# A change to a kernel

A Trainium2 kernel in Tile. Each change is traced through the code before it is run; then its result is given, and at the end why.

## The inputs

From the reference program:

~~~python
D_MODEL = 1024
BATCH = 1
SEQ = 1024
DEPTH = 1
N_META = 16
EPS = 1e-6
D_FF = 2816
CHUNK = 64
A_DK = 128
A_DV = 128
A_HEADS = D_MODEL // A_DV
A_CONV = 4
A_WK = A_HEADS * A_DK
A_WV = A_HEADS * A_DV
B_N = 64
B_HEADS = D_MODEL // B_N
B_W = B_HEADS * B_N
W_LORA = 64
AA_LORA = 64
G_LORA = 160
B_GN_EPS = B_N * 1e-5
B_COLS = 3 * B_W + W_LORA + AA_LORA + G_LORA
IN_SIZES = (A_WK, A_WK, A_WV, A_WV, A_HEADS, A_HEADS, B_COLS, D_MODEL, D_MODEL)
IN_TOTAL = sum(IN_SIZES)
kernel_name = "meta_macaron_deltanet_rwkv7_hybrid"
_drawn_inputs = setup_inputs
def setup_inputs(seed: int = 0) -> dict:
    key = jax.random.key(seed)
    ks = jax.random.split(key, 32)
    f32 = jnp.float32
    def nrm(k, shape, scale):
        return jax.random.normal(k, shape, f32) * scale
    def gain(k, shape):
        return 1.0 + 0.02 * jax.random.normal(k, shape, f32)
    dt = jnp.exp(jax.random.uniform(ks[8], (DEPTH, A_HEADS), f32, np.log(1e-3), np.log(1e-1)))
    return {
        "x": nrm(ks[0], (BATCH, SEQ, D_MODEL), 1.0),
        "meta_tokens": nrm(ks[1], (N_META, D_MODEL), 1.0),
        "ffn1_norm": gain(ks[2], (DEPTH, D_MODEL)),
        "ffn1_w_gu": nrm(ks[3], (DEPTH, D_MODEL, 2 * D_FF), D_MODEL ** -0.5),
        "ffn1_w_down": nrm(ks[4], (DEPTH, D_FF, D_MODEL), D_FF ** -0.5),
        "mix_norm": gain(ks[5], (DEPTH, D_MODEL)),
        "w_in": nrm(ks[6], (DEPTH, D_MODEL, IN_TOTAL), D_MODEL ** -0.5),
        "a_conv_w": nrm(ks[7], (DEPTH, A_CONV, 2 * A_WK + A_WV), A_CONV ** -0.5),
        "a_log_rate": jnp.log(jax.random.uniform(ks[9], (DEPTH, A_HEADS), f32, 1.0, 16.0)),
        "a_dt_bias": dt + jnp.log(-jnp.expm1(-dt)),
        "a_out_norm": gain(ks[10], (DEPTH, A_DV)),
        "b_shift_mu": jax.random.uniform(ks[11], (DEPTH, B_COLS), f32, 0.0, 1.0),
        "b_w0": jax.random.uniform(ks[12], (DEPTH, B_W), f32, -6.5, -1.5),
        "b_w_up": nrm(ks[13], (DEPTH, W_LORA, B_W), 0.5 * W_LORA ** -0.5),
        "b_a0": nrm(ks[14], (DEPTH, B_W), 0.1),
        "b_a_up": nrm(ks[15], (DEPTH, AA_LORA, B_W), AA_LORA ** -0.5),
        "b_g_up": nrm(ks[16], (DEPTH, G_LORA, B_W), G_LORA ** -0.5),
        "b_k_k": 0.85 + 0.05 * jax.random.normal(ks[17], (DEPTH, B_W), f32),
        "b_k_a": 1.0 + 0.05 * jax.random.normal(ks[18], (DEPTH, B_W), f32),
        "b_r_k": nrm(ks[19], (DEPTH, B_HEADS, B_N), 0.1),
        "b_ln_gain": gain(ks[20], (DEPTH, B_W)),
        "b_ln_bias": nrm(ks[21], (DEPTH, B_W), 0.02),
        "w_out": nrm(ks[22], (DEPTH, D_MODEL, D_MODEL), D_MODEL ** -0.5),
        "ffn2_norm": gain(ks[23], (DEPTH, D_MODEL)),
        "ffn2_w_gu": nrm(ks[24], (DEPTH, D_MODEL, 2 * D_FF), D_MODEL ** -0.5),
        "ffn2_w_down": nrm(ks[25], (DEPTH, D_FF, D_MODEL), D_FF ** -0.5),
        "final_norm": gain(ks[26], (D_MODEL,)),
    }
def setup_inputs(seed=0):
    import zlib
    import numpy as np
    out = dict(_drawn_inputs(seed))
    spreads = {}
    factors = {'ffn1_norm': 5.68,
     'mix_norm': 3.77,
     'a_out_norm': 30.28,
     'b_w_up': 8.0,
     'b_a0': 6.094,
     'b_k_k': 151.496,
     'b_k_a': 4.226,
     'b_ln_gain': 200.0,
     'b_ln_bias': 200.0,
     'ffn2_norm': 23.717,
     'final_norm': 22.074}
    for name, (base, spread) in spreads.items():
        noise = np.random.default_rng([zlib.crc32(name.encode()), seed]).standard_normal(out[name].shape)
        drawn = base * np.exp(spread * noise) if base else spread * noise
        out[name] = __import__('jax').numpy.asarray(drawn.astype(out[name].dtype))
    for name, factor in factors.items():
        out[name] = (out[name] * factor).astype(out[name].dtype)
    return out
~~~

## The kernel

This version passes the check below. Parts that the changes do not touch are left out, as marked.

~~~python
import math
from contextlib import ExitStack
import numpy as np
import concourse.bass as bass
import concourse.tile as tile
from concourse import mybir
F32 = mybir.dt.float32
F32R = mybir.dt.float32r
AF = mybir.ActivationFunctionType
ALU = mybir.AluOpType
P = 128
D = 1024
KD = D // P
# ... lines 14 to 17 left out
NF = DFF // P
SEGS = [(512, 528, 16), (0, 512, 0)]
ROW = lambda n: -(-n // 64) * 64
FULL = 512
CB = 64
NCB = FULL // CB
# ... lines 24 to 28 left out
HS = (slice(0, 64), slice(64, 128))
EO = (slice(0, NCB, 2), slice(1, NCB, 2))
CDEC = math.exp(-0.5)
EPS = 1e-6
NJ = 8
# ... lines 34 to 36 left out
HK = KD // 2
HF = NF // 2
CHUNKS = ((0, 6), (6, 5))
FORMS = ("t4", "t1", "t2", "b22", "b11", "t3", "b21")
ADDS = ((2,), (1, 3), (1, 2, 3), (1,), (0, 1, 2, 3), (2, 3), (0,))
LAST = len(FORMS) - 1
# ... lines 43 to 92 left out
def build(tc, nc, a):
    ctx = ExitStack()
    with ctx:
# ... lines 96 to 98 left out
        pad = ctx.enter_context(tc.tile_pool(name="pad", bufs=1, side="right"))
        nc.vector.memset(pad.tile([P, 24], F32, name="pad"), 0.0)
        const = ctx.enter_context(tc.tile_pool(name="const", bufs=1))
        wp = ctx.enter_context(tc.tile_pool(name="wp", bufs=2))
        dram = ctx.enter_context(tc.tile_pool(name="dram", bufs=1, space=bass.MemoryType.DRAM))
        g.mmctx = ctx.enter_context(ExitStack())
# ... lines 105 to 119 left out
        hdr = [dram.tile([KD, P, sn], F32, name=f"hdr{s}") for s, (_, sn, _) in enumerate(SEGS)]
        mdr = [dram.tile([NJ, P, FULL], F32, name=f"mdr{s}") for s in range(2)]
        g.hdr, g.mdr = hdr, mdr
        g.sdr = dram.tile([NJ, P, P + CB], F32, name="sdr")
        g.gdr = [dram.tile([NJ, FULL], F32, name=f"gdr{s}") for s in range(2)]
        g.rdr = dram.tile([P, FULL], F32, name="rdr")
        g.h2dr = dram.tile([KD, P, FULL], F32, name="h2dr")
        g.h3dr = dram.tile([KD, P, FULL], F32, name="h3dr")
        g.frm = dram.tile([len(FORMS), HF, P, T // 2], F32, name="frm")
# ... lines 129 to 132 left out
def split(g, src, hi, lo, eng=None, hi_eng=None):
    if hi_eng:
        hi_eng.tensor_copy(hi, src)
    else:
        g.nc.scalar.activation(hi, src, AF.Copy)
    (eng or g.nc.vector).tensor_tensor(lo, src, hi.bitcast(F32), op=ALU.subtract)
LORA = (56, 57, 58)
USES = {"segment": LORA, "new_b": (48, 40, 32), "new_a": (8, 0, 16), "gates": (24, 59, 67)}
def schedule():
    last = 2 * NJ - 1
# ... lines 143 to 145 left out
    for it in range(last + 1):
        order = {NJ - 2: BEFORE_SWITCH, NJ - 1: SWITCH, last - 1: LAST_BUT_ONE, last: FINAL}.get(it, REGULAR)
        for act in order.split():
            if act == "segment":
                yield act, 1
            else:
                yield act.rstrip("+"), it + act.count("+")
FIRST = "decay new_b tokens new_a decay+ operands inverses new_b+ new_a+"
REGULAR = "merge_blocks transitions operands+ inverses+ chains gates finish decay++ new_b++ new_a++"
BEFORE_SWITCH = "merge_blocks transitions operands+ inverses+ chains gates finish banks gates+ segment decay++ new_b++ tokens++ new_a++"
SWITCH = "merge_blocks transitions operands+ inverses+ chains finish decay++ new_b++ new_a++"
LAST_BUT_ONE = "merge_blocks transitions operands+ inverses+ chains gates finish"
FINAL = "gates merge_blocks transitions chains fill finish"
def weight_order():
    def down_order(n):
        for r in range(len(FORMS)):
            for m in range(HK):
                for k0, kk in CHUNKS:
                    yield f"wdn{n}", (r, m, k0), kk
    def tiles(cts, j=0):
# ... lines 166 to 170 left out
    for _ in range(2):
# ... lines 172 to 175 left out
def in_turn(g, out, src):
    with ExitStack() as behind:
        if g.turn:
            behind.enter_context(g.tc.issue_after(g.turn.ins))
        g.turn = g.nc.sync.dma_start(out, src)
def block(g, name, m, i, j, k0=0, kk=HF):
    return g.a[name][m + HK * i][:, HF * j + k0 : HF * j + k0 + kk]
def down_weights(g, name, raw, r, m, k0, kk):
# ... lines 184 to 190 left out
    if r == LAST:
# ... lines 192 to 195 left out
def fetchw(g):
# ... lines 197 to 210 left out
    if down and idx[0] == LAST and g.held:
# ... lines 212 to 228 left out
def main_banks(g, w, n, banks=6):
    g.mmctx.close()
    g.mmw = w
    pool = lambda name, bufs: g.mmctx.enter_context(
        g.tc.tile_pool(name=name, bufs=bufs, space=bass.MemoryType.PSUM, reuse_waits="tile"))
    g.mm = pool("mm", n)
    g.mx = pool("mx", banks - n * w)
# ... lines 236 to 247 left out
class Rms:
# ... lines 249 to 262 left out
    def finish(self, out, last=None):
        g, nc = self.g, self.g.nc
        ts = [self.acc] + ([] if last is None else [self.square(last)])
        for c0, cn in halves(self.n):
# ... lines 267 to 284 left out
    ps = [g.mx.tile([P, 512], F32, name="nps", tag="mx")[:, :cn] for _, cn in halves(n)]
# ... lines 286 to 288 left out
        for p, (c0, cn) in zip(ps, halves(n)):
            nc.tensor.matmul(p, lhsT=g.C("ones"), rhs=t[:, c0 : c0 + cn], start=k == 0, stop=k == KD - 1)
    rs = ga_tile(g, n, "nrs")
    for p, (c0, cn) in zip(ps, halves(n)):
# ... lines 293 to 350 left out
def quarters(g, which, p, gu, sums=None, slot=0):
# ... lines 352 to 368 left out
    sums = sums or nc.gpsimd
    sums.tensor_tensor(a22, a21, a22, op=ALU.add)
    sums.tensor_tensor(a21, a11, a21, op=ALU.subtract)
    sums.tensor_tensor(a11, a22, a11, op=ALU.subtract)
    sums.tensor_tensor(a12, a12, a11, op=ALU.subtract)
# ... lines 374 to 381 left out
def gate_up(g, which, n, w, b):
# ... lines 383 to 385 left out
        ps = mm_tile(g, "pg", n)
        for c0, cn in halves(n):
# ... lines 388 to 404 left out
        ps = mm_tile(g, "pg", n)
        for c0, cn in halves(n):
# ... lines 407 to 419 left out
    def mul(x, y, p, form=None):
# ... lines 421 to 463 left out
    for i, (p, gu) in enumerate(units):
# ... lines 465 to 493 left out
        add(c21, c21, product(l["22"], b["t4"]))
# ... lines 495 to 497 left out
        else:
            mul(c21, g21, p, "b21")
            if p < HF - 1:
                sub(g21, c21, g22, p, "t4")
# ... lines 502 to 507 left out
class Hidden:
    def __init__(self, g, n, pools, which):
        self.g, self.n, self.pools, self.loads, self.at = g, n, pools, [], {}
        self.name = f"wdn{which}"
        self.order = [(r, p) for r in range(len(FORMS)) for p in range(HF)]
        self.slots, self.even, self.odd = [], [], []
    def places(self, *names):
        got = []
        for x in names:
            t = self.pools[x].tile([P, HK, 2, ROW(self.n)], F32R, name="form", tag=f"b{x}", bufs=1)
            got += [t[:, i, :, : self.n] for i in range(HK)]
        return got
    def ahead(self):
        g = self.g
        g.wcount, g.turn, g.held, g.direct = 0, None, [], self.direct
        sums = lambda m: g.nc.sync.dma_start(g.wsum[:, m], block(g, self.name, m, 1, 1))
        self.even += self.places("11", "21")
        self.slots = self.even[:]
        self.load(8, 0)
# ... lines 527 to 533 left out
        self.slots = self.even[:HF]
        self.load(HF, 0)
# ... lines 536 to 541 left out
        self.split(HF - 1)
        for m in (2, 3):
            sums(m)
        yield
    def direct(self, src):
        rp, t = self.loads[HF - 1]
        split(self.g, src, t[:, 0, :], t[:, 1, :])
        self.at[rp] = t
    def arrange(self, spare, last):
        e, o = self.even, self.odd
        self.slots = e[:HF] + (o[:HF] + e[:HF]) * 2 + o[:HF] + o[HF:] + [spare] + last
    def load(self, upto, done):
        while len(self.loads) < min(upto, len(self.slots)):
            i = len(self.loads)
            rp, t = self.order[i], self.slots[i]
            if max([-9] + [r for (r, _), o in self.loads if o is t]) >= done:
                break
            if i != HF - 1:
                in_turn(self.g, t[:, 1, :].bitcast(F32), self.g.frm[rp][:, : self.n])
            self.loads.append((rp, t))
# ... lines 562 to 566 left out
    def step(self, r, m):
        self.load(HF * (r + 1) + ((0, 4, 8, 11) if r else (3, 6, 9, 11))[m], r - (m == 0))
        self.split(HF * (r + 1) + (0, 0, 4, 8)[m])
def down(g, hs, which, n, hidden, hooks):
    nc = g.nc
    def product(r, m, ws, parts):
        pd = mm_tile(g, "pd", n)
        for (k0, kk), w in zip(CHUNKS, ws):
            wd = w(k0)
            for c0, cn in parts:
                for k in range(k0, k0 + kk):
                    x = hidden.at[r, k]
                    for i, (u, v) in enumerate(((0, 0), (0, 1), (1, 0))):
                        nc.tensor.matmul(pd[:, c0 : c0 + cn], lhsT=wd[:, u, k - k0, :], rhs=x[:, v, c0 : c0 + cn],
                                         start=k + i == 0, stop=k == HF - 1 and i == 2)
        c0 = parts[0][0]
        cn = sum(x for _, x in parts)
        for o in ADDS[r]:
            t0 = o % 2 * n + c0
            hv = hs[m + o // 2 * HK][:, t0 : t0 + cn]
            nc.vector.scalar_tensor_tensor(hv, pd[:, c0 : c0 + cn], 0.5, hv, op0=ALU.mult, op1=ALU.add)
    for r in range(len(FORMS)):
        cols = halves(n)
        kept = {}
        for m in range(HK):
            hidden.step(r, m)
            def w(k0):
                kept[m, k0] = loadw(g, f"wdn{which}", r, m, k0)
                if k0:
                    hooks.before(r, m)
                return kept[m, k0]
            product(r, m, (w, w), cols[-1:] if r == LAST else cols)
            hooks.after(r, m, 0)
        if r == LAST and len(cols) > 1:
            for m in range(HK):
# ... lines 602 to 605 left out
                hooks.after(r, m, 1)
def residuals(r, m, load):
    if r == 0:
        if m == 0:
            load(HK, 0)
# ... lines 611 to 617 left out
    more = second_half(g, hs, gname, n, b)
# ... lines 619 to 630 left out
def ffn1(g):
    tc, nc = g.tc, g.nc
    n = T // 2
    with ExitStack() as ctx:
        right = ExitStack()
        early = ExitStack()
        pools = {}
        for names, pool in ((("11", "21", "t2"), early.enter_context(
                tc.tile_pool(name="f1a", bufs=1, side="right", reuse_waits="tile"))),
                (("t3", "22", "t4", "t1"), ctx.enter_context(tc.tile_pool(name="f1b", bufs=1, reuse_waits="tile")))):
            pools.update({x: pool for x in names})
        b = {x: p.tile([P, HK, 2, ROW(n)], F32R, name=f"b{x}", tag=f"b{x}", bufs=1)[:, :, :, :n]
             for x, p in pools.items()}
        b["12"] = b["t4"]
        g.wx = right.enter_context(tc.tile_pool(name="wx", bufs=1, side="right", reuse_waits="tile"))
        g.ga = right.enter_context(tc.tile_pool(name="ga", bufs=1, side="right", reuse_waits="tile"))
        with tc.tile_pool(name="f1n", bufs=1, reuse_waits="tile") as sp:
# ... lines 648 to 665 left out
        hidden = Hidden(g, n, pools, 1)
        wp = ctx.enter_context(tc.tile_pool(name="ws", bufs=1, reuse_waits="tile"))
        g.wsum = wp.tile([P, HK, HF, P], F32, name="wsum", tag="wsum", bufs=1)
        with tc.tile_pool(name="gs", bufs=1, reuse_waits="tile") as sp:
            gu.send((hidden.ahead(), sp))
        right.close()
        xctx = ExitStack()
        sp = ctx.enter_context(tc.tile_pool(name="f1", bufs=1, reuse_waits="tile"))
        hs = {k: sp.tile([P, T], F32, name=f"h{k}") for k in (3, 7, 2, 6, 5, 1, 0, 4)}
        spare = sp.tile([P, 2, ROW(n)], F32R, name="form")[:, :, :n]
        hidden.odd = hidden.places("t3", "22", "t4", "t1")
        hidden.arrange(spare, [])
        g.wthird = ctx.enter_context(tc.tile_pool(name="wd", bufs=1, reuse_waits="tile"))
        hooks = K()
        def residual(k, half):
            sl = slice(half * n, half * n + n)
            in_turn(g, hs[k][:, sl], g.a["hT"][k][:, sl])
        hooks.before = lambda r, m: residuals(r, m, residual)
        def before_last():
            early.close()
            t = wp.tile([P, 5, 2, ROW(n)], F32R, name="form", tag="wsum", bufs=1)
            hidden.slots += [t[:, i, :, :n] for i in range(5)]
            hidden.load(len(hidden.slots), LAST)
            for x in ("t3", "22"):
                t = pools[x].tile([P, 3, 2, CHUNKS[0][1], P], F32R, name="w", tag=f"b{x}", bufs=1)
                g.held += [t[:, i] for i in range(3)]
            g.upctx = ExitStack()
            cp = g.upctx.enter_context(tc.tile_pool(name="ckp", bufs=1, side="right", reuse_waits="tile"))
            g.ck = cp.tile([P, NSB - P + 32], F32, name="ck")[:, : NSB - P]
            in_turn(g, g.ck, g.a["ck"][:, P:NSB])
            g.up = g.upctx.enter_context(tc.tile_pool(name="up", bufs=1, side="right", reuse_waits="tile"))
            g.un = xctx.enter_context(tc.tile_pool(name="un", bufs=1, side="right", reuse_waits="tile"))
            with ExitStack() as after:
                for x in g.silus:
                    after.enter_context(tc.issue_after(x.ins))
                nc.scalar.preload_act_table_set("natural_log_exp_and_others")
            hooks.rms = [Rms(g, lambda: g.un.tile([P, 528], F32, name="nsq", tag="nsq", bufs=4), n,
                             add_on=nc.gpsimd if s else None) for s, (_, n, _) in enumerate(SEGS)]
            hooks.todo = []
            for s in range(2):
                for k in range(HK, KD):
                    squares(s, k)
        def squares(s, k):
            t0, sn, _ = SEGS[s]
            hooks.rms[s].add(hs[k][:, t0 : t0 + sn])
            nc.sync.dma_start(g.hdr[s][k], hs[k][:, t0 : t0 + sn])
        def after(r, m, s):
            if r < LAST:
                if r == LAST - 1 and m == HK - 1:
# ... lines 715 to 717 left out
            if m == HK - 1:
                rs = g.un.tile([P, 528], F32, name="nrs", tag="nrs", bufs=2)
                hooks.rms[s].finish(rs)
                if s == 0:
                    g.u = []
                    hooks.todo = [(k, rs) for k in range(KD)]
                else:
                    nc.sync.dma_start(g.rdr, rs[:, :FULL])
            for k, rs in hooks.todo[: 2 * s]:
                t = g.un.tile([P, 528], F32, name="nt", tag="nt", bufs=2)
                nc.vector.scalar_tensor_tensor(t, hs[k][:, SEGS[0][0] :], g.V("gm", k), rs, op0=ALU.mult, op1=ALU.mult)
                g.u.append(u_tile(g, t, nc.gpsimd if k % 2 else None))
            del hooks.todo[: 2 * s]
        hooks.after = after
        down(g, hs, 1, n, hidden, hooks)
        xctx.close()
def ffn2(g):
    tc, nc = g.tc, g.nc
    n = FULL
    main_banks(g, 1, 6, 8)
    with ExitStack() as ctx:
        right = ExitStack()
        bp = ctx.enter_context(tc.tile_pool(name="f2b", bufs=1, reuse_waits="tile"))
        pools = {x: bp for x in ("11", "21")}
        b = {x: bp.tile([P, HK, 2, n], F32R, name=f"b{x}", tag=f"b{x}", bufs=1) for x in pools}
        g.ga = ctx.enter_context(tc.tile_pool(name="ga", bufs=1, reuse_waits="tile"))
        with tc.tile_pool(name="f2n", bufs=1, reuse_waits="tile") as sp:
# ... lines 745 to 748 left out
            for _ in first_half(g, hs, "g2", n, b, False):
# ... lines 750 to 753 left out
            cp = ctx.enter_context(tc.tile_pool(name="f2c", bufs=1, side="right", reuse_waits="tile"))
            pools.update({x: cp for x in ("t2", "t3", "22", "t4", "t1")})
            b.update({x: cp.tile([P, HK, 2, n], F32R, name=f"b{x}", tag=f"b{x}", bufs=1) for x in pools if x not in b})
            g.wx = right.enter_context(tc.tile_pool(name="wx", bufs=1, side="right", reuse_waits="tile"))
            b["12"] = b["t4"]
# ... lines 759 to 766 left out
        hidden = Hidden(g, n, pools, 2)
        wp = ctx.enter_context(tc.tile_pool(name="ws", bufs=1, reuse_waits="tile"))
        g.wsum = wp.tile([P, HK, HF, P], F32, name="wsum", tag="wsum", bufs=1)
        with tc.tile_pool(name="gs", bufs=1, reuse_waits="tile") as sp:
            gu.send((hidden.ahead(), sp))
        right.close()
        sp = ctx.enter_context(tc.tile_pool(name="f2", bufs=1, reuse_waits="tile"))
        hs = {k: sp.tile([P, SEQ], F32, name=f"hh{k}") for k in (3, 7, 2, 6, 5, 1, 0, 4)}
        g.wthird = ctx.enter_context(tc.tile_pool(name="wd", bufs=1, reuse_waits="tile"))
        hidden.odd = hidden.places("t3", "22", "t4", "t1")
        e = hidden.even
        hidden.arrange(e[HF], e[4:9])
        hooks = K()
        hooks.rows = {}
        def residual(k, half):
            in_turn(g, hs[k][:, half * n : half * n + n], (g.h2dr, g.h3dr)[half][k])
        hooks.before = lambda r, m: residuals(r, m, residual)
        fp = ctx.enter_context(tc.tile_pool(name="fp", bufs=1, reuse_waits="tile"))
        def final_tiles(s):
            new = lambda pool, tag, m: pool.tile([P, m, n], F32, name="fin", tag=tag, bufs=1)
            if s:
# ... lines 788 to 791 left out
            hooks.rows[s] = rows[3], rows[4:]
# ... lines 793 to 796 left out
        def after(r, m, _):
            if r == LAST - 1 and m == HK - 1:
# ... lines 799 to 802 left out
                hooks.sum, blk = final_tiles(0), block(0)
                for k in range(HK, KD):
                    hooks.sum.add(blk(k))
            elif r == LAST:
                if m < HK - 1:
                    hooks.sum.add(block(0)(m))
                else:
                    final(0, hooks.sum, block(0)(m))
        def final(s, rms, last):
            blk = block(s)
            rs, rows = hooks.rows[s]
            rms.finish(rs, last)
# ... lines 815 to 819 left out
                else:
                    nc.vector.scalar_tensor_tensor(o, blk(k), g.V("gf", k), rs, op0=ALU.mult, op1=ALU.mult)
                (nc.sync if k % 2 else nc.scalar).dma_start(g.a["out"][k][:, s * n : (s + 1) * n], o)
        hooks.after = after
        down(g, hs, 2, n, hidden, hooks)
def middle(g):
    tc, nc = g.tc, g.nc
    g.mmctx.close()
    with ExitStack() as ctx:
        g.ch = ctx.enter_context(tc.tile_pool(name="ch", bufs=2, space=bass.MemoryType.PSUM, reuse_waits="tile"))
        ctx.callback(g.mmctx.close)
        ep = lambda name, bufs=1: ctx.enter_context(tc.tile_pool(name=name, bufs=bufs, reuse_waits="tile"))
        g.ms = ep("ms")
        g.st = ep("st")
        ms = g.ms
        g.carB = ms.tile([P, 27], F32, name="carB")
        g.carA = ms.tile([P, 24, 3], F32, name="carA")
        g.nrate = ms.tile([P, 1], F32, name="nrate")
        nc.scalar.activation(g.nrate[64:72], g.V("lr")[64:72], AF.Exp)
        nc.vector.tensor_scalar(g.nrate[64:72], g.nrate[64:72], -1.0, None, op0=ALU.mult)
        g.Y = [ms.tile([P, NT, P], F32, name=f"Y{i}") for i in range(2)]
        g.XA = ms.tile([CB, NCA, 2, 2, 16], F32, name="XA")
        g.Ub = ms.tile([115, 32, 32], F32, name="Ub")
        g.mt = ms.tile([P, NCB, P], F32, name="mt")
# ... lines 844 to 854 left out
        g.sums = {}
# ... lines 856 to 859 left out
        for act, it in schedule():
# ... lines 861 to 864 left out
            elif act == "decay":
                steps[it] = decay(g, it)
            else:
                ACTIONS[act](g, steps[it])
def fill(g, q):
    nc = g.nc
    def add(m):
        ho = tmp_tile(g, "ho")[:, :FULL]
# ... lines 873 to 878 left out
    return g.st.tile([P, w], F32, name=name, tag="tmp", bufs=NTMP)
def ch3(ap, c):
    return ap.rearrange("p (a b) -> p a b", b=c)
# ... lines 882 to 898 left out
def u_tile(g, src, eng=None):
    n = src.shape[-1]
    uk = g.up.tile([P, 2, ROW(528)], F32R, name="uk", tag="uk", bufs=8)[:, :, 528 - n : 528]
    split(g, src, uk[:, 0, :], uk[:, 1, :], eng)
    return uk
# ... lines 904 to 914 left out
        ps = mm_tile(g, "pwo")
        mm3(g, ps, w, KD, lambda k: (mg[k][:, 0, :FULL], mg[k][:, 1, :FULL]))
        g.nc.vector.tensor_tensor(ho, ps, ho, op=ALU.add)
# ... lines 918 to 921 left out
    ps = mm_tile(g, "pp", n, FULL // 2 + c.off)
    for c0, cn in halves(n, FULL // 2 + c.off):
# ... lines 924 to 928 left out
    ps = proj(g, c, ct)
# ... lines 930 to 980 left out
def tokens(g, q):
# ... lines 982 to 984 left out
    ps = g.mx.tile([P, 512], F32, name="tkp", tag="mx")
# ... lines 986 to 992 left out
    if c.s == 0:
        tkm = g.st.tile([16, 24], F32, name="tkm", tag="tkm")
        ps = g.mx.tile([P, 512], F32, name="tkp2", tag="mx")
# ... lines 996 to 1003 left out
def colsum(g, ps, w, hi, lo):
    for i, x in enumerate((hi, lo)):
        g.nc.tensor.matmul(ps, lhsT=g.sums[w], rhs=x, start=i == 0, stop=i == 1)
# ... lines 1007 to 1009 left out
def colsum_rsqrt(g, w, src, sq, out, n, scale, eps, pre=1.0, bias=None, pool="mx"):
# ... lines 1011 to 1015 left out
    for c0, cn in halves(n):
        ps = getattr(g, pool).tile([P, 512], F32, name="cs", tag=pool)
        colsum(g, ps[:, :cn], w, hi[:, c0 : c0 + cn], lo[:, c0 : c0 + cn])
        nc.scalar.activation(out[:, c0 : c0 + cn], ps[:, :cn], AF.Ln, bias=eps, scale=scale)
# ... lines 1020 to 1023 left out
def tok(i, h):
    return h ^ (i & 1)
def key(i, h):
    return 1 - tok(i, h)
def run(g, pool, name, *kinds):
    ps, out, used = {}, [], [0, 0]
    for f in kinds:
        ds = [f(i, 0)[2] ^ f(i, 0)[3] for i in range(2)]
        at = []
        for d in ds:
            if d not in ps:
                ps[d] = pool.tile([P, 512], F32, name=name, tag=pool.name)
            at.append(used[d])
            used[d] += NCB // 2 * CB
        for i in range(NCB):
            e, c0 = ds[i & 1], at[i & 1] + i // 2 * CB
            for h in range(2):
                l, r, src, dst = f(i, h)
                assert src ^ dst == e
                g.nc.tensor.matmul(ps[e][HS[dst], c0 : c0 + CB], lhsT=l, rhs=r, start=True, stop=True)
        out.append([(ch3(ps[d][:, c0 : c0 + NCB // 2 * CB], CB), cs) for d, c0, cs in zip(ds, at, EO)])
    return out
def decay(g, it):
    nc, st, V = g.nc, g.st, g.V
    c = g.seg
    q = K()
    q.c, q.it, q.j, q.s, q.n, q.off = c, it, it % NJ, c.s, c.n, c.off
    j, n, off = q.j, c.n, c.off
    meta = q.s == 0
    fs = slice(off, off + FULL)
    tmp = lambda name, w=528: tmp_tile(g, name, w)
# ... lines 1055 to 1057 left out
    nc.scalar.activation(up[:, 0:2, :], raw, AF.Copy)
    for i, sl in enumerate(HS):
        nc.vector.tensor_tensor(up[sl, 2 + i, :], raw[sl, i, :], up[sl, i, :].bitcast(F32), op=ALU.subtract)
    Ls, sw, av = tmp("Ls"), tmp("sw"), tmp("av")
    for c0, cn in halves(n):
        pw = g.mx.tile([P, 512], F32, name="pw", tag="mx")
        cs = slice(c0, c0 + cn)
        nc.tensor.matmul(pw[:, :cn], lhsT=up[:, 0, :], rhs=c.ws[:, cs], start=True, stop=False)
        nc.tensor.matmul(pw[:, :cn], lhsT=up[:, 2, :], rhs=c.ws[:, cs], start=False, stop=True)
        nc.scalar.activation(sw[:, c0 : c0 + cn], pw[:, :cn], AF.Exp, scale=-1.0, bias=V("w0", j))
        pa = g.mx.tile([P, 512], F32, name="pa", tag="mx")
        nc.tensor.matmul(pa[:, :cn], lhsT=up[:, 1, :], rhs=c.as_[:, cs], start=True, stop=False)
        nc.tensor.matmul(pa[:, :cn], lhsT=up[:, 3, :], rhs=c.as_[:, cs], start=False, stop=True)
        nc.scalar.activation(av[:, c0 : c0 + cn], pa[:, :cn], AF.Exp, scale=-1.0, bias=V("a0", j))
# ... lines 1072 to 1078 left out
    ELx = tmp("ELx", 520).rearrange("p (c t) -> p c t", t=CB + 1)
    nc.gpsimd.memset(ELx[:, :, 0:1], 1.0)
    nc.scalar.activation(ELx[:, :, 1:], ch3(Ls[:, fs], CB), AF.Exp, scale=-CDEC)
    gam = q.gam = st.tile([P, NCB], F32, name="gam", tag="gam", bufs=2)
    nc.gpsimd.tensor_copy(gam.unsqueeze(2), ELx[:, :, CB : CB + 1])
# ... lines 1084 to 1089 left out
def new_b(g, q):
    nc, st, V, c, j, n, off, it = g.nc, g.st, g.V, q.c, q.j, q.n, q.off, q.it
    meta = q.s == 0
    fs = slice(off, off + FULL)
# ... lines 1094 to 1096 left out
    Vs = q.Vs = st.tile([P, NCB, CB], F32, name="Vs", tag="Vs", bufs=2)
    k = shifted(g, c, 40 + j, 8 + j, "kB")
    for ps, cs in run(g, g.mx, "vbp", lambda i, h: (v[HS[h], off + i * CB : off + (i + 1) * CB],
                                                    g.C("cmat")[HS[h], HS[h]], h, key(i, h)))[0]:
        nc.scalar.activation(Vs[:, cs], ps, AF.Copy)
    if meta:
        ps = g.mx.tile([P, 512], F32, name="vbm", tag="mx")
# ... lines 1104 to 1113 left out
    BK = q.BK = st.tile([P, NCB, 2, CB], F32, name="BK", tag="BK")
# ... lines 1115 to 1117 left out
    AR = q.AR = st.tile([P, NCB, 2, CB], F32, name="AR", tag="AR", bufs=2)
# ... lines 1119 to 1127 left out
    ps = g.mx.tile([P, 512], F32, name="bon", tag="mx")
# ... lines 1129 to 1132 left out
def new_a(g, q):
    nc, st, V, c, j, n, off = g.nc, g.st, g.V, q.c, q.j, q.n, q.off
# ... lines 1135 to 1139 left out
        ps = proj(g, c, ct)
# ... lines 1141 to 1161 left out
    ps = g.mx.tile([P, 512], F32, name="vap", tag="mx")
    for i in range(NCA):
        nc.tensor.transpose(ps[:, i * P : (i + 1) * P], acc[:, off + i * CA : off + (i + 1) * CA], g.C("ident"))
# ... lines 1165 to 1167 left out
        ps = g.mx.tile([P, 512], F32, name="vmp", tag="mx")
        nc.tensor.matmul(ps[:16, 0:P], lhsT=acc[:, 0:16], rhs=g.C("ident"), start=True, stop=True)
        nc.scalar.activation(vkm[:, 0, :], ps[:16, 0:P], AF.Copy)
def operands(g, q):
    nc, st, V, c, j, n, off = g.nc, g.st, g.V, q.c, q.j, q.n, q.off
# ... lines 1173 to 1175 left out
    kq, AR, BK = q.kq, q.AR, q.BK
    LT = q.LT = st.tile([P, NCB, 2, P], F32, name="LT", tag="LT", bufs=2)
    for c4 in range(0, NCB, 4):
        ps = [g.mx.tile([P, 512], F32, name="grb", tag="mx") for _ in range(2)]
# ... lines 1180 to 1190 left out
        ps = g.mx.tile([P, 512], F32, name="gbm", tag="mx")
# ... lines 1192 to 1196 left out
    E = ch3(tmp("E", 512), CA)
    kts = st.tile([P, NCA], F32, name="kts", tag="kts")
    gp = tmp("gp", FULL)
    nc.sync.dma_start(gp, g.gdr[q.s][j].unsqueeze(0).to_broadcast([P, FULL]))
    gpv = ch3(gp, CA)
# ... lines 1202 to 1206 left out
    nc.vector.tensor_tensor(kts.unsqueeze(2), gpv[:, :, CA - 1 : CA], gcol, op=ALU.subtract)
# ... lines 1208 to 1211 left out
    nc.gpsimd.tensor_copy(egl.unsqueeze(2), ch3(eg, CA)[:, :, CA - 1 : CA])
    attn = q.attn = st.tile([P, NCA, CA], F32, name="attn", tag="attn", bufs=2)
    UA = q.UA = st.tile([P, NCA, CA], F32, name="UA", tag="UA", bufs=1)
    for b in range(2):
        ps = g.mx.tile([P, 512], F32, name="gra", tag="mx")
# ... lines 1217 to 1226 left out
    if meta:
        gm = g.mx.tile([P, 512], F32, name="gm", tag="mx")
        selh = g.C("ident")[64:72, 64 + j : 65 + j].to_broadcast([8, P])
# ... lines 1230 to 1237 left out
        gm2 = g.mx.tile([P, 512], F32, name="gm2", tag="mx")
# ... lines 1239 to 1242 left out
    BKt = q.BKt = st.tile([P, NCB, 2, CB], F32, name="BKt", tag="BKt")
    ident = g.C("ident")
    ps = [g.mx.tile([P, 512], F32, name="bkt", tag="mx") for _ in range(2)]
    for i in range(NCB):
        for d in range(2):
            for h in range(2):
                nc.tensor.matmul(ps[d][HS[h ^ d], i * CB : (i + 1) * CB], lhsT=BK[HS[h], i, d ^ (i & 1)],
                                 rhs=ident[HS[h], HS[h]], start=True, stop=True)
    for d in range(2):
        nc.scalar.activation(BKt[:, :, d], ch3(ps[d], CB), AF.Copy)
    Vs = q.Vs
    at = q.at = st.tile([P, NCB, CB], F32, name="at", tag="at")
    yb = q.yb = st.tile([P, FULL], F32, name="yb", tag="yb", bufs=2)
    def vr(i, h):
        k = key(i, h)
        return Vs[HS[k], i], LT[HS[k], i, 1 - (i & 1), CB:], k, h
    pa, pr = run(g, g.mx, "vp", lambda i, h: (AR[HS[h], i, 0, :], ident[HS[h], HS[h]], h, tok(i, h)), vr)
    for ps, cs in pa:
        nc.scalar.activation(at[:, cs], ps, AF.Copy)
    for ps, cs in pr:
        nc.scalar.activation(ch3(yb, CB)[:, cs], ps, AF.Copy)
    if meta:
        btm = q.btm = st.tile([64, P], F32, name="btm", tag="btm", bufs=2)
        ps = g.mx.tile([P, 512], F32, name="btp", tag="mx")
        nc.tensor.matmul(ps[:64, 0:P], lhsT=g.bkm, rhs=g.C("ident"), start=True, stop=True)
        nc.scalar.activation(btm, ps[:64, 0:P], AF.Copy)
    ktl = q.ktl = st.tile([P, NCA, P], F32, name="ktl", tag="ktl", bufs=2)
    ps = g.mx.tile([P, 512], F32, name="ktp", tag="mx")
    for i in range(NCA):
        nc.tensor.transpose(ps[:, i * P : (i + 1) * P], kq[:, 0, off + i * CA : off + (i + 1) * CA], g.C("ident"))
    nc.vector.tensor_tensor(ktl, ch3(ps, P), kts.unsqueeze(2).to_broadcast([P, NCA, P]), op=ALU.mult)
    if meta:
        vkm = q.vkm
        ps = g.mx.tile([P, 512], F32, name="vmp", tag="mx")
        nc.tensor.matmul(ps[:16, 0:P], lhsT=kq[:, 0, 0:16], rhs=g.C("ident"), start=True, stop=True)
        nc.scalar.activation(vkm[:, 1, :], ps[:16, 0:P], AF.Identity, scale=em[:, 1, 0:1])
    nc.vector.tensor_tensor(kq[:, :, fs], kq[:, :, fs], eg.unsqueeze(1).to_broadcast([P, 2, FULL]), op=ALU.mult)
    SA = q.SA = st.tile([P, P], F32, name="SA", tag="SA", bufs=2)
    SB = q.SB = st.tile([P, CB], F32, name="SB", tag="SB", bufs=2)
# ... lines 1282 to 1284 left out
def inverse_inputs(g, q):
# ... lines 1286 to 1288 left out
    for b in range(4):
        sl, lo = slice(32 * b, 32 * b + 32), 32 * (b % 2)
        for e, cs in enumerate(EO):
            nc.sync.dma_start(sv[b][:, cs], q.LT[sl, cs, e, lo : lo + 32])
    for b in range(4):
        sl = slice(32 * b, 32 * b + 32)
        nc.sync.dma_start(sv[b][:, NCB:], q.UA[sl, :, 32 * b : 32 * b + 32])
# ... lines 1296 to 1303 left out
def inverses(g, q):
    nc, st = g.nc, g.st
# ... lines 1306 to 1318 left out
    for i in range(31):
        nt, ncc = 31 - i, i // 2 + 1
# ... lines 1321 to 1329 left out
    Y, XA = g.Y[q.it % 2], g.XA
# ... lines 1331 to 1333 left out
    for b in (1, 3, 0, 2):
        sl = slice(32 * b, 32 * b + 32)
        nc.sync.dma_start(Y[sl, :, 32 * b : 32 * b + 32], yv[b])
        if b < 2:
            nc.gpsimd.tensor_copy(XA[sl, :, b, :, :], Xc[sl, NCB:])
# ... lines 1339 to 1343 left out
def merge_blocks(g, q):
    nc, st = g.nc, g.st
    LT, UA, Xc, XA = q.LT, q.UA, q.Xc, g.XA
# ... lines 1347 to 1349 left out
    ps = g.ch.tile([P, 512], F32, name="iv1", tag="ch")
    for t in range(NT):
        for o in (0, 64):
            u12 = LT[o : o + 32, t, t & 1, 32:64] if t < NCB else UA[o : o + 32, t - NCB, o + 32 : o + 64]
            nc.tensor.matmul(ps[o + 32 : o + 64, t * 32 : t * 32 + 32], lhsT=u12, rhs=nat(Xc[o : o + 32, t]),
                             start=True, stop=True)
    for o in (0, 64):
        nc.scalar.activation(T1[o + 32 : o + 64], ch3(ps[o + 32 : o + 64, 0:384], 32), AF.Copy)
    ps2 = g.ch.tile([P, 512], F32, name="iv2", tag="ch")
# ... lines 1359 to 1363 left out
    for i in range(NCA):
        nc.tensor.matmul(ps2[32:64, i * 32 : i * 32 + 32], lhsT=Y[32:64, NCB + i, 32:64], rhs=T1[32:64, NCB + i],
                         start=True, stop=True)
    nc.scalar.activation(Y[0:32, :, 32:64], ch3(ps2[0:32, 0:384], 32), AF.Copy)
    nc.vector.tensor_copy(Y[64:96, :, 96:128], ch3(ps2[64:96, 0:384], 32))
    nc.vector.tensor_copy(XA[32:64, :, 0, :, :], ps2[32:64, 0 : NCA * 32].rearrange("p (t c r) -> p t r c", r=2, c=16))
    ps3 = g.ch.tile([P, 512], F32, name="iv3", tag="ch")
# ... lines 1371 to 1374 left out
    nc.scalar.activation(T64[64:128], ch3(ps3[64:128, 0:256], 64), AF.Copy)
    ps4 = g.ch.tile([P, 512], F32, name="iv4", tag="ch")
    for i in range(NCA):
        nc.tensor.matmul(ps4[0:64, i * 64 : i * 64 + 64], lhsT=T64[64:128, i], rhs=Y[64:128, NCB + i, 64:128],
                         start=True, stop=True)
    nc.vector.tensor_copy(Y[0:64, NCB:, 64:128], ch3(ps4[0:64, 0:256], 64))
def transitions(g, q):
    nc, st = g.nc, g.st
    Y = g.Y[q.it % 2]
    AR, LT, BKt, Vs, yb = q.AR, q.LT, q.BKt, q.Vs, ch3(q.yb, CB)
    vbk = q.vbk = st.tile([P, NCB, CB], F32, name="vbk", tag="vbk")
    xa, xv = (st.tile([P, NCB, CB], F32, name=x, tag=x) for x in ("xa", "xv"))
    vka = q.at
    def solved(r):
        def f(i, h):
            t = tok(i, h)
            return Y[HS[t], i, HS[t]], r[HS[t], i], t, t
        return f
    def by_tok(l, r):
        def f(i, h):
            t = tok(i, h)
            return l(HS[t], i), r(HS[t], i), t, h
        return f
    def va(i, h):
        k = key(i, h)
        return LT[HS[k], i, 1 - (i & 1), :CB], Vs[HS[k], i], k, 1 - k
    def vb(i, h):
        k = key(i, h)
        return BKt[HS[k], i, 1 - (i & 1)], Vs[HS[k], i], k, h
    px, pv = run(g, g.ch, "xp", solved(q.at), va)
    for ps, cs in pv:
        nc.scalar.activation(vka[:, cs], ps, AF.Copy)
    for ps, cs in px:
        nc.scalar.activation(xa[:, cs], ps, AF.Copy)
    for ps, cs in run(g, g.ch, "xp", solved(vka))[0]:
        nc.scalar.activation(xv[:, cs], ps, AF.Copy)
    for ps, cs in run(g, g.ch, "vp", vb)[0]:
        nc.scalar.activation(vbk[:, cs], ps, AF.Copy)
    bt = lambda r, i: BKt[r, i, i & 1]
    br = lambda r, i: LT[r, i, i & 1, CB:]
    pm, pr = run(g, g.ch, "mp", by_tok(lambda r, i: xa[r, i], bt), by_tok(lambda r, i: xa[r, i], br))
    for ps, cs in pm:
        for hp in HS:
            nc.vector.tensor_tensor(g.mt[hp, cs, hp], ps[hp], g.C("ident")[hp, hp].unsqueeze(1).to_broadcast([CB, NCB // 2, CB]),
                                    op=ALU.add)
    for ps, cs in pr:
        nc.vector.tensor_tensor(AR[:, cs, 1, :], ps, AR[:, cs, 1, :], op=ALU.add)
    pn, py = run(g, g.ch, "np", by_tok(bt, lambda r, i: xv[r, i]), by_tok(lambda r, i: xv[r, i], br))
    for ps, cs in pn:
        nc.vector.tensor_tensor(vbk[:, cs], ps, vbk[:, cs], op=ALU.add)
    nc.vector.tensor_tensor(vbk, vbk, q.gam.unsqueeze(2).to_broadcast([P, NCB, CB]), op=ALU.mult)
    for ps, cs in py:
        nc.vector.tensor_tensor(yb[:, cs], ps, yb[:, cs], op=ALU.add)
def chains(g, q):
    nc, st, c, j = g.nc, g.st, q.c, q.j
    meta = q.s == 0
    Y = g.Y[q.it % 2]
    S, SB = q.SA, q.SB
    Va, ktl, attn, egl = q.Va, q.ktl, q.attn, q.egl
    kqg = q.kq[:, :, q.off : q.off + FULL]
    hs = lambda h: slice(64 * h, 64 * h + 64)
    pt = lambda name: g.ch.tile([P, 512], F32, name=name, tag="ch")
    if meta:
        ym, ltm, uvm = q.ym, q.ltm, g.uvm[q.it % 2]
        ps = pt("bm1")
# ... lines 1440 to 1443 left out
        ps = pt("bm2")
        for h in range(2):
            nc.tensor.matmul(ps[32:48, hs(h)], lhsT=ym[32:48, h, :], rhs=rhm[32:48, hs(h)], start=True, stop=True)
        nc.scalar.activation(uvm[32:48, :], ps[32:48, :P], AF.Copy)
        ps = pt("bm3")
# ... lines 1449 to 1452 left out
        ps = pt("am1")
# ... lines 1454 to 1456 left out
        ps = pt("am2")
# ... lines 1458 to 1460 left out
    def chunk_a(i):
        csl = slice(i * CA, (i + 1) * CA)
        p1 = pt("p1")
# ... lines 1464 to 1468 left out
        p2 = pt("p2")
        m = nc.tensor.matmul(p2[:, :P], lhsT=Y[:, NCB + i, :], rhs=rh, start=True, stop=True)
# ... lines 1471 to 1474 left out
        pq = pt("pq")
        nc.tensor.matmul(pq[:, :CA], lhsT=S, rhs=kqg[:, 1, csl], start=True, stop=False)
        nc.tensor.matmul(pq[:, :CA], lhsT=vn, rhs=attn[:, i, :], start=False, stop=True)
        p3 = pt("p3")
        nc.tensor.matmul(p3[:, :P], lhsT=ktl[:, i, :], rhs=vn, start=True, stop=True)
        nc.vector.scalar_tensor_tensor(S, S, egl[:, i : i + 1], p3[:, :P], op0=ALU.mult, op1=ALU.add)
        nc.scalar.activation(oa[:, csl], pq[:, :CA], AF.Copy)
    SBs = st.tile([P, NCB + 1, CB], F32, name="SBs", tag="SBs")
    nc.gpsimd.tensor_copy(SBs[:, 0], SB)
    def chunk_b(i):
        ps = pt("b1")
        nc.tensor.matmul(ps[:, :CB], lhsT=g.mt[:, i], rhs=SBs[:, i], start=True, stop=True)
        nc.vector.scalar_tensor_tensor(SBs[:, i + 1], ps[:, :CB], q.gam[:, i : i + 1], q.vbk[:, i],
                                       op0=ALU.mult, op1=ALU.add)
    for i in range(NCA):
        chunk_a(i)
    ps = pt("bq")
    for i in range(NCB):
        for hp in HS:
            nc.tensor.matmul(ps[hp, i * CB : (i + 1) * CB], lhsT=SBs[hp, i], rhs=q.AR[hp, i, 1, :],
                             start=True, stop=True)
    nc.vector.tensor_tensor(q.yb, ps, q.yb, op=ALU.add)
    if meta:
        nc.sync.dma_start(g.sdr[j][:, :P], S)
        nc.sync.dma_start(g.sdr[j][:, P:], SBs[:, NCB])
def gates(g, q):
    nc, st, c, j = g.nc, g.st, q.c, q.j
    raw = st.tile([P, 2, P], F32, name="ugr", tag="upr")
    nc.sync.dma_start(raw, g.a["upg"][j])
    up = st.tile([P, 3, P], F32R, name="ug", tag="ug")
    split(g, raw[:, 0, :], up[:, 0, :], up[:, 1, :])
    nc.scalar.activation(up[:, 2, :], raw[:, 1, :], AF.Copy)
# ... lines 1507 to 1509 left out
    zg = q.zg = st.tile([P, FULL], F32, name="zg", tag="zg")
# ... lines 1511 to 1513 left out
    gs = st.tile([P, FULL], F32, name="gs", tag="ro")
# ... lines 1515 to 1517 left out
    gg = q.gg = st.tile([P, FULL], F32, name="gg", tag="gg")
    sigm(nc, gg, pgb, scale=-1.0)
    ps = mm_tile(g, "gat")
    for i, (l, r) in enumerate(((up[:, 0, :], c.gd[:, 0, :]), (up[:, 0, :], c.gd[:, 1, :]),
                                (up[:, 1, :], c.gd[:, 0, :]), (up[:, 2, :], c.g3))):
        nc.tensor.matmul(ps, lhsT=l, rhs=r, start=i == 0, stop=i == 3)
    nc.vector.tensor_tensor(gg, ps, gg, op=ALU.mult)
def finish(g, q):
    nc, st, V, j = g.nc, g.st, g.V, q.j
    oa, yb, zg, gg = q.oa, q.yb, q.zg, q.gg
    sq = q.Va.rearrange("p c m -> p (c m)")
    ro = st.tile([P, FULL], F32, name="ro", tag="ro")
    colsum_rsqrt(g, "ones", oa, sq, ro, FULL, 1.0 / P, V("eps"), pool="ch")
    nc.vector.tensor_tensor(oa, oa, ro, op=ALU.mult)
    nc.vector.scalar_tensor_tensor(oa, oa, V("aog"), zg, op0=ALU.mult, op1=ALU.mult)
    sq = q.AR[:, 0:4].rearrange("p c y m -> p (c y m)")
    rg = st.tile([P, FULL], F32, name="rg", tag="ro")
    colsum_rsqrt(g, "bd", yb, sq, rg, FULL, 1.0 / 64, V("gneps"), pool="ch")
    nc.vector.scalar_tensor_tensor(yb, yb, V("lng", j), rg, op0=ALU.mult, op1=ALU.mult)
    nc.vector.scalar_tensor_tensor(yb, yb, V("lnb", j), q.bv, op0=ALU.add, op1=ALU.add)
    nc.vector.tensor_tensor(yb, yb, gg, op=ALU.mult)
    nc.vector.tensor_tensor(yb, yb, oa, op=ALU.add)
    if q.it + 1 < 2 * NJ:
        nc.sync.dma_start(g.mdr[q.s][j], yb)
    else:
        g.mg.append(u_tile(g, yb))
ACTIONS = {"new_b": new_b, "tokens": tokens, "new_a": new_a, "operands": operands, "inverses": inverses, "merge_blocks": merge_blocks, "transitions": transitions,
           "chains": chains,
           "gates": gates, "finish": finish, "fill": fill}
def layout(inp):
    f = lambda n: np.asarray(inp[n])
    A = np.ascontiguousarray
    out = {}
    x = f("x")[0]
    h = np.concatenate([x[FULL:], f("meta_tokens"), x[:FULL]], 0)
# ... lines 1553 to 1620 left out
~~~

## The check

Each version is built for the chip and then run in the instruction-level simulator with its race detector on. The run must end, and the outputs must be finite and agree with the reference within bounds. A version can fail by a data race, a semaphore race, a deadlock, NaN or inf, wrong values, a read of memory that it has not written, or a refusal by the build. The simulator fills memory that was never written with NaN and refuses most reads of bytes that still belong to an earlier tile. Tile gives a tile its slot at its first write; tiles of one tag take their slots in the order in which the code first writes them, while other ready work may be reordered; a deadlock over slots is found when the kernel is built.

## Change 1, to the kernel above

~~~diff
--- before.py
+++ after.py
@@ -1043,6 +1043,16 @@
                 g.nc.tensor.matmul(ps[e][HS[dst], c0 : c0 + CB], lhsT=l, rhs=r, start=True, stop=True)
         out.append([(ch3(ps[d][:, c0 : c0 + NCB // 2 * CB], CB), cs) for d, c0, cs in zip(ds, at, EO)])
     return out
+def run_sums(g, pool, name, *terms):
+    ps = [pool.tile([P, 512], F32, name=name, tag=pool.name)[:, : NCB // 2 * CB] for _ in range(2)]
+    for n, f in enumerate(terms):
+        for i in range(NCB):
+            c0 = i // 2 * CB
+            for h in range(2):
+                l, r, _, dst = f(i, h)
+                g.nc.tensor.matmul(ps[i & 1][HS[dst], c0 : c0 + CB], lhsT=l, rhs=r,
+                                   start=n == 0 and i < 2, stop=n == len(terms) - 1)
+    return [(ch3(p, CB), cs) for p, cs in zip(ps, EO)]
 def decay(g, it):
     nc, st, V = g.nc, g.st, g.V
     c = g.seg
@@ -1250,17 +1260,10 @@
                                  rhs=ident[HS[h], HS[h]], start=True, stop=True)
     for d in range(2):
         nc.scalar.activation(BKt[:, :, d], ch3(ps[d], CB), AF.Copy)
-    Vs = q.Vs
     at = q.at = st.tile([P, NCB, CB], F32, name="at", tag="at")
-    yb = q.yb = st.tile([P, FULL], F32, name="yb", tag="yb", bufs=2)
-    def vr(i, h):
-        k = key(i, h)
-        return Vs[HS[k], i], LT[HS[k], i, 1 - (i & 1), CB:], k, h
-    pa, pr = run(g, g.mx, "vp", lambda i, h: (AR[HS[h], i, 0, :], ident[HS[h], HS[h]], h, tok(i, h)), vr)
+    pa, = run(g, g.mx, "vp", lambda i, h: (AR[HS[h], i, 0, :], ident[HS[h], HS[h]], h, tok(i, h)))
     for ps, cs in pa:
         nc.scalar.activation(at[:, cs], ps, AF.Copy)
-    for ps, cs in pr:
-        nc.scalar.activation(ch3(yb, CB)[:, cs], ps, AF.Copy)
     if meta:
         btm = q.btm = st.tile([64, P], F32, name="btm", tag="btm", bufs=2)
         ps = g.mx.tile([P, 512], F32, name="btp", tag="mx")
@@ -1381,9 +1384,10 @@
 def transitions(g, q):
     nc, st = g.nc, g.st
     Y = g.Y[q.it % 2]
-    AR, LT, BKt, Vs, yb = q.AR, q.LT, q.BKt, q.Vs, ch3(q.yb, CB)
+    AR, LT, BKt, Vs = q.AR, q.LT, q.BKt, q.Vs
     vbk = q.vbk = st.tile([P, NCB, CB], F32, name="vbk", tag="vbk")
     xa, xv = (st.tile([P, NCB, CB], F32, name=x, tag=x) for x in ("xa", "xv"))
+    q.xv = xv
     vka = q.at
     def solved(r):
         def f(i, h):
@@ -1408,8 +1412,6 @@
         nc.scalar.activation(xa[:, cs], ps, AF.Copy)
     for ps, cs in run(g, g.ch, "xp", solved(vka))[0]:
         nc.scalar.activation(xv[:, cs], ps, AF.Copy)
-    for ps, cs in run(g, g.ch, "vp", vb)[0]:
-        nc.scalar.activation(vbk[:, cs], ps, AF.Copy)
     bt = lambda r, i: BKt[r, i, i & 1]
     br = lambda r, i: LT[r, i, i & 1, CB:]
     pm, pr = run(g, g.ch, "mp", by_tok(lambda r, i: xa[r, i], bt), by_tok(lambda r, i: xa[r, i], br))
@@ -1419,12 +1421,8 @@
                                     op=ALU.add)
     for ps, cs in pr:
         nc.vector.tensor_tensor(AR[:, cs, 1, :], ps, AR[:, cs, 1, :], op=ALU.add)
-    pn, py = run(g, g.ch, "np", by_tok(bt, lambda r, i: xv[r, i]), by_tok(lambda r, i: xv[r, i], br))
-    for ps, cs in pn:
-        nc.vector.tensor_tensor(vbk[:, cs], ps, vbk[:, cs], op=ALU.add)
-    nc.vector.tensor_tensor(vbk, vbk, q.gam.unsqueeze(2).to_broadcast([P, NCB, CB]), op=ALU.mult)
-    for ps, cs in py:
-        nc.vector.tensor_tensor(yb[:, cs], ps, yb[:, cs], op=ALU.add)
+    for ps, cs in run_sums(g, g.ch, "np", vb, by_tok(bt, lambda r, i: xv[r, i])):
+        nc.vector.tensor_tensor(vbk[:, cs], ps, q.gam[:, cs].unsqueeze(2).to_broadcast([P, NCB // 2, CB]), op=ALU.mult)
 def chains(g, q):
     nc, st, c, j = g.nc, g.st, q.c, q.j
     meta = q.s == 0
@@ -1488,12 +1486,17 @@
                                        op0=ALU.mult, op1=ALU.add)
     for i in range(NCA):
         chunk_a(i)
-    ps = pt("bq")
-    for i in range(NCB):
-        for hp in HS:
-            nc.tensor.matmul(ps[hp, i * CB : (i + 1) * CB], lhsT=SBs[hp, i], rhs=q.AR[hp, i, 1, :],
-                             start=True, stop=True)
-    nc.vector.tensor_tensor(q.yb, ps, q.yb, op=ALU.add)
+    yb = q.yb = st.tile([P, FULL], F32, name="yb", tag="yb")
+    def from_values(i, h):
+        k = key(i, h)
+        return q.Vs[HS[k], i], q.LT[HS[k], i, 1 - (i & 1), CB:], k, h
+    def from_solved(i, h):
+        t = tok(i, h)
+        return q.xv[HS[t], i], q.LT[HS[t], i, i & 1, CB:], t, h
+    def from_state(i, h):
+        return SBs[HS[h], i], q.AR[HS[h], i, 1, :], h, h
+    for ps, cs in run_sums(g, g.ch, "bq", from_values, from_solved, from_state):
+        nc.scalar.activation(ch3(yb, CB)[:, cs], ps, AF.Copy)
     if meta:
         nc.sync.dma_start(g.sdr[j][:, :P], S)
         nc.sync.dma_start(g.sdr[j][:, P:], SBs[:, NCB])
~~~

### Trace

1. The hunks, in order.
 - New `run_sums`: two PSUM tiles of `pool`, chosen by `i & 1`. Each term adds 16 matmuls with `start=n == 0 and i < 2`.
 - `operands`: the `vr` product, its copy into `yb`, and the `yb` tile (bufs=2) leave. `run` keeps one kind.
 - `transitions`: `yb` leaves and `q.xv = xv` is added. The separate `vb` product leaves. The `np` pair and its additions become `run_sums(vb, by_tok(bt, xv))` followed by one multiply with `gam` per bank. The `py` product leaves.
 - `chains`: `yb` is made here in tag "yb" with the pool's default bufs. Three terms `from_values`, `from_solved`, `from_state` go through `run_sums` in `ch`, then ScalarE copies to `yb`.

2. Algebra of `vbk`. Before: copy of vb, plus pn, times `gam`. After: the PSUM sum times `q.gam[:, cs]`. With `EO[0] = slice(0, 8, 2)` the slice has 4 chunks, matching `ch3(p, CB)` of 256 columns. The shapes are [128, 4, 64] on all three operands. One PSUM input on VectorE and an fp32 SBUF output are legal.

3. Algebra of `yb`. Before: vr + py + bq. `from_values` has the operands of `vr`, `from_solved` those of `by_tok(xv, br)`, and `from_state` those of the old "bq" loop. `q.AR[..., 1, :]` is updated in `transitions` before `chains`, as before. The same three terms are summed.

4. Do the written-bits work out? Bank 0, n=0: i=0 h=0 writes partitions 0-63, columns 0-63 with start, and h=1 writes partitions 64-127 with start. The PSUM page of the Trainium skill says that start clears the whole bank on the quadrants written, so all four quadrants of bank 0 are clear apart from the columns just written. For i=2, 4, 6, start is False on columns 64, 128, 192: bits clear, so overwrite. Bank 1 repeats this with i=1, then 3, 5, 7. For n=1, i=0, start is False and the bits are set, so it adds. i=7 in the last term lands at columns 192-255 and adds. For all terms dst is `h`, so both halves are covered. By the written bits, the values are right if the matmuls execute in program order.

5. Lifetimes. `Vs` has bufs=2; `new_b++` for it+2 follows `chains` of it in REGULAR, so the extra reader in `chains` precedes the slot's next first write. `LT` has bufs=2 and `operands+` for it+1 uses the other slot; it+2 comes one round later. `xv` is single and next written by `transitions` of it+1, after `chains` of it. `BKt` is single; its last reader stays in `transitions`, while `operands+` follows it. No slot cycle appears.

6. `yb` with one slot: first write in `chains`, last use in `finish` (the DMA to `g.mdr`, or `u_tile` at the end). Every schedule string puts `finish` of it before `chains` of it+1. The slot release makes the next write wait. Whether any left-out line of `operands` reads `q.yb` cannot be told; the printed remainder does not.

7. `g.ch` has bufs=2 and `run_sums` takes both slots. Its writes start with i=0 (tile 0) and i=1 (tile 1), and each is released by its evacuation. In `transitions`, `run` for mp had two tiles whose readers do not need the np tiles. This closes.

8. Which rows of the array feed each bank and quadrant? The old `run` picks the bank by `f(i, 0)[2] ^ f(i, 0)[3]` and has `assert src ^ dst == e`. Thus within a bank each output half always comes from one row half. `run_sums` drops `src` (`l, r, _, dst`) and picks the bank by `i & 1`.
 - `vb`, i even, bank 0: src = key(i,h) = 1-h, dst = h. Row half 1 feeds partitions 0-63 and row half 0 feeds partitions 64-127.
 - `by_tok(bt, xv)`, i even, bank 0: src = tok = h, dst = h. Row half 0 feeds partitions 0-63.
 - i odd, bank 1: `vb` has src = h; `by_tok` has src = 1-h. Again the two terms differ.
 
 The second term therefore writes the same bytes of the same bank and quadrants from the other row tile.

9. Same count in `chains`. Bank 0: values src=1-h, solved src=h, state src=h. Bank 1: values src=h, solved src=1-h, state src=h. Bank 0 changes row tile once, bank 1 twice.

10. Does anything order the two row tiles? Around the first boundary: n=0, i=6, h=0 is row half 1 to bank 0, partitions 0-63. Then come i=6 h=1, i=7 h=0, i=7 h=1, and n=1, i=0, h=0 is row half 0 to bank 0, partitions 0-63. All are TensorE instructions with no other engine's read in between, so no semaphore wait separates them. The PSUM page of the Trainium skill says that different row tiles cannot access one PSUM bank at the same time, that software has to synchronise them, and that two such writes into one bank × quadrant raise a collision. Tile gives two TensorE instructions queue order only, which is enough except across row tiles.

11. Could the queue order suffice? The TensorE page of the Trainium skill says matmuls start and complete in program order, but also that tiles in distinct row groups run concurrently with starts about 4 ns apart. A 64-column matmul takes longer than that, and only three matmuls stand between the two accesses. In-order completion of a pair does not keep their write streams apart. The intervening matmuls on the same row half may space them physically, but no wait expresses it. The accumulation order itself does not add a wait either.

12. Did the old code meet this? `run` by its assert did not. The `BKt` loop uses `HS[h ^ d]` in bank d, so src^dst = d there. The old "bq" used `hp` to `hp`. All kept one row half per bank half; the new helper is the first to mix them.

13. Weighing. By the written bits the values hold, and lifetimes, shapes and slots hold. The row-tile mix recurs in every `transitions` and `chains`, on every schedule, first in the np sum of the first iteration. The forecast is a PSUM bank conflict reported as a race. The remaining doubt is whether the detector counts the spacing of the in-order queue as order.

Verdict before the run: it fails with a data race (chance of passing: 24 in 100).

### Result

The version failed with a data race.

~~~text
PsumBankConflict: PSUM bank conflict (core 0): PE WRITE(np_9412) and the earlier PE WRITE(np_9412) both use PSUM bank 1, partitions 0-31, and nothing orders them: the earlier instruction is PE instruction #6867 and engine PE is only synchronized with PE instructions through #6823. PSUM collision: two Tensor Engine matmuls from different row tiles (stationary operands at SBUF partitions 64 and 0, tiling mode 64x64) write the same PSUM bank quadrant (partitions 0-63 and 0-63) without ordering. The PE array runs different row tiles of one tiling mode concurrently; on trn2 this is NRT error 1004 (PSUM_COLLISION) at 4 or more fp32 columns per matmul and silently wrong sums at 1-2 columns.
Prior Instruction I-9426 :  PE Matmult out=[dt.float32@np_9412_set+192:[[512, 64], [1, 64]]] in=[dt.float32@Vs_8016_set+33152:[[512, 64], [1, 64]], dt.float32@BKt_8598_set+66368:[[1024, 64], [1, 64]]] start_tensor_calc=False stop_tensor_calc=False tile_size=(64, 64) tile_position=(64, 0) 
Current Instruction I-9430 :  PE Matmult out=[dt.float32@np_9412_set:[[512, 64], [1, 64]]] in=[dt.float32@xv_9314_set:[[512, 64], [1, 64]], dt.float32@BKt_8598_set:[[1024, 64], [1, 64]]] start_tensor_calc=False stop_tensor_calc=True tile_size=(64, 64) tile_position=(0, 0) 
~~~

## Trying a fix

Steps 8 and 10 found this: I-9426 (`Vs`, row 64, #6867) and I-9430 (`xv`, row 0) share `np_9412`, while PE is synchronized only through #6823. `run_sums` needs banks chosen by `src ^ dst`, in `transitions` and `chains` alike, with VectorE joining the two sums.

~~~diff
--- before.py
+++ after.py
@@ -1045,13 +1045,14 @@
     return out
 def run_sums(g, pool, name, *terms):
-    ps = [pool.tile([P, 512], F32, name=name, tag=pool.name)[:, : NCB // 2 * CB] for _ in range(2)]
-    for n, f in enumerate(terms):
-        for i in range(NCB):
-            c0 = i // 2 * CB
-            for h in range(2):
-                l, r, _, dst = f(i, h)
-                g.nc.tensor.matmul(ps[i & 1][HS[dst], c0 : c0 + CB], lhsT=l, rhs=r,
-                                   start=n == 0 and i < 2, stop=n == len(terms) - 1)
-    return [(ch3(p, CB), cs) for p, cs in zip(ps, EO)]
+    ps = [pool.tile([P, 512], F32, name=name, tag=pool.name) for _ in range(2)]
+    for i in range(NCB):
+        for h in range(2):
+            ops = [f(i, h) for f in terms]
+            for e, p in enumerate(ps):
+                mine = [x for x in ops if x[2] ^ x[3] == e]
+                for n, (l, r, _, dst) in enumerate(mine):
+                    g.nc.tensor.matmul(p[HS[dst], i * CB : (i + 1) * CB], lhsT=l, rhs=r,
+                                       start=n == 0, stop=n == len(mine) - 1)
+    return [ch3(p, CB) for p in ps]
 def decay(g, it):
     nc, st, V = g.nc, g.st, g.V
@@ -1422,6 +1423,8 @@
     for ps, cs in pr:
         nc.vector.tensor_tensor(AR[:, cs, 1, :], ps, AR[:, cs, 1, :], op=ALU.add)
-    for ps, cs in run_sums(g, g.ch, "np", vb, by_tok(bt, lambda r, i: xv[r, i])):
-        nc.vector.tensor_tensor(vbk[:, cs], ps, q.gam[:, cs].unsqueeze(2).to_broadcast([P, NCB // 2, CB]), op=ALU.mult)
+    p0, p1 = run_sums(g, g.ch, "np", vb, by_tok(bt, lambda r, i: xv[r, i]))
+    nc.scalar.activation(vbk, p0, AF.Copy)
+    nc.vector.tensor_tensor(vbk, p1, vbk, op=ALU.add)
+    nc.vector.tensor_tensor(vbk, vbk, q.gam.unsqueeze(2).to_broadcast([P, NCB, CB]), op=ALU.mult)
 def chains(g, q):
     nc, st, c, j = g.nc, g.st, q.c, q.j
@@ -1496,6 +1499,7 @@
     def from_state(i, h):
         return SBs[HS[h], i], q.AR[HS[h], i, 1, :], h, h
-    for ps, cs in run_sums(g, g.ch, "bq", from_values, from_solved, from_state):
-        nc.scalar.activation(ch3(yb, CB)[:, cs], ps, AF.Copy)
+    p0, p1 = run_sums(g, g.ch, "bq", from_values, from_solved, from_state)
+    nc.scalar.activation(ch3(yb, CB), p0, AF.Copy)
+    nc.vector.tensor_tensor(ch3(yb, CB), p1, ch3(yb, CB), op=ALU.add)
     if meta:
         nc.sync.dma_start(g.sdr[j][:, :P], S)
~~~

In bank e, output half dst now always comes from row half dst ^ e, so no quadrant mixes row tiles. Each chunk lies in both banks: 8 × 64 = 512 columns, one full bank each, and still two `ch` slots. Each group closes before the next start in its bank and quadrant, so cleared bits do no harm. The remaining risk is a fault in the new lifetimes of `xv`, `Vs` or `yb` that the collision hid; the schedule speaks against it. Chance of passing: 88 in 100.

The patched version passed the check.

The run confirms that no bank conflict or later fault is left in the simulator; the patched version was not run on a chip. The patch cures the fault. It gives up part of the change: in `transitions` nothing accumulates in PSUM any more, and in `chains` one bank sums two terms and the other holds the third. The single `yb` slot stays. The run did not test the "bq" hunk alone, and no other printed place needs mending.

## Why change 1 failed

The message and the PSUM page of the Trainium skill give the rule: different row tiles may not access one bank at the same time, and software must order them. The page measured error 1004 at four or more columns. These matmuls have 64, so a chip is exposed too, though this kernel was not run on one. Before the change, `assert src ^ dst == e` in `run` protected these products.

The trace in hindsight. The forecast was right. Steps 8 and 10 decided it; step 10 named the very pair that the message prints.

In step 11, "The intervening matmuls on the same row half" cannot mean all three. Of the three, `key(6, 1)` and `key(7, 0)` give half 0, and `key(7, 1)` gives half 1. Nothing in the finding rests on it.

The result settles the doubt in steps 11 and 13: the detector does not take queue order as ordering between row tiles of one tiling mode. The failing run stopped before it could report step 9's second place, the "bq" sum; the patched version chooses its banks by `src ^ dst` as well. Step 6 left open whether unprinted lines of `operands` read `q.yb`. The patched version still first sets it in `chains`, and it passed, so a needed read there is unlikely.

To carry over. When separate matmul products are merged into one PSUM accumulation, compute for every term the start partition of its operands against the output's bank and quadrant. If two terms reach one bank quadrant from different row tiles of one tiling mode with no wait or explicit drain between them, queue order does not protect them.
